# Column-pass weight tiling changed to two-row-block by 512-column tiles, with a reordered tail and evacuation, plus regrouped matmuls in the feature-major up projection

A Trainium2 kernel in Tile, reviewed for correctness before it was run.

## The reference

~~~python
import math
import jax, jax.numpy as jnp
from jax import lax
import numpy as np
D_MODEL = 2048
BATCH = 1
SEQ = 256
DEPTH = 2
N_HEADS = 32
N_KV_HEADS = 4
HEAD_DIM = D_MODEL // N_HEADS
GROUP = N_HEADS // N_KV_HEADS
Q_DIM = N_HEADS * HEAD_DIM
KV_DIM = N_KV_HEADS * HEAD_DIM
D_FF = 4 * D_MODEL
WINDOW = 128
MOBA_BLOCK = 256
MOBA_TOPK = 3
MOBA_Q_CHUNK = 16
N_A_LAYERS = (DEPTH + 1) // 2
N_B_LAYERS = DEPTH - N_A_LAYERS
RMS_EPS = 1e-6
NEG_INF = -1e30
kernel_name = "yoco_swa_sink_moba_hybrid"
def rmsnorm(x, g):
    xf = x.astype(jnp.float32)
    y = xf * lax.rsqrt(jnp.mean(xf * xf, axis=-1, keepdims=True) + RMS_EPS)
    return (y * g.astype(jnp.float32)).astype(x.dtype)
def alibi_slopes(n):
    return jnp.exp2(-8.0 * jnp.arange(1, n + 1, dtype=jnp.float32) / n)
def sq_relu_mlp(x, w_up, w_down):
    h = jax.nn.relu(x @ w_up)
    return (h * h) @ w_down
def sliding_window_sink_attention(q, k, v, sinks, slopes):
    B, T, H, dh = q.shape
    nb = T // WINDOW
    qb = q.reshape(B, nb, WINDOW, N_KV_HEADS, GROUP, dh)
    kb = k.reshape(B, nb, WINDOW, N_KV_HEADS, dh)
    vb = v.reshape(B, nb, WINDOW, N_KV_HEADS, dh)
    def with_prev(a):
        prev = jnp.concatenate([jnp.zeros_like(a[:, :1]), a[:, :-1]], axis=1)
        return jnp.concatenate([prev, a], axis=2)
    kk, vv = with_prev(kb), with_prev(vb)
    s = jnp.einsum('bnqkgd,bnskd->bkgnqs', qb, kk).astype(jnp.float32) * (1.0 / math.sqrt(dh))
    qi = jnp.arange(WINDOW)[:, None] + WINDOW
    si = jnp.arange(2 * WINDOW)[None, :]
    dist = qi - si
    band = (dist >= 0) & (dist < WINDOW)
    n_idx = jnp.arange(nb)[:, None, None]
    mask = band[None] & ((n_idx > 0) | (si[None] >= WINDOW))
    bias = -slopes[:, :, None, None, None] * dist.astype(jnp.float32)[None, None, None]
    s = jnp.where(mask, s + bias, NEG_INF)
    sink = jnp.broadcast_to(sinks.astype(jnp.float32).reshape(N_KV_HEADS, GROUP, 1, 1, 1),
                            s.shape[:-1] + (1,))
    p = jax.nn.softmax(jnp.concatenate([s, sink], axis=-1), axis=-1)[..., :-1]
    o = jnp.einsum('bkgnqs,bnskd->bnqkgd', p.astype(v.dtype), vv)
    return o.reshape(B, T, H * dh)
def moba_shared_kv_side(x, kv_norm, w_kv_shared):
    B, T, _ = x.shape
    kv = rmsnorm(x, kv_norm) @ w_kv_shared
    k, v = jnp.split(kv, [KV_DIM], axis=-1)
    nblk = -(-T // MOBA_BLOCK)
    pad = nblk * MOBA_BLOCK - T
    def blocks(a):
        a = jnp.pad(a.reshape(B, T, N_KV_HEADS, HEAD_DIM), ((0, 0), (0, pad), (0, 0), (0, 0)))
        return a.reshape(B, nblk, MOBA_BLOCK, N_KV_HEADS, HEAD_DIM).transpose(0, 3, 1, 2, 4)
    kblk, vblk = blocks(k), blocks(v)
    counts = jnp.clip(T - jnp.arange(nblk) * MOBA_BLOCK, 1, MOBA_BLOCK).astype(jnp.float32)
    kmean = (kblk.astype(jnp.float32).sum(axis=3) / counts[:, None]).astype(k.dtype)
    return kblk, vblk, kmean
def moba_attention(q, kblk, vblk, kmean, slopes):
    B, T, H, dh = q.shape
    nblk = kblk.shape[2]
    ks = min(MOBA_TOPK, nblk)
    scale = 1.0 / math.sqrt(dh)
    q5 = q.reshape(B, T, N_KV_HEADS, GROUP, dh)
    gate = jnp.einsum('btkgd,bknd->bkgtn', q5, kmean).astype(jnp.float32)
    qblock = jnp.arange(T) // MOBA_BLOCK
    past = jnp.arange(nblk)[None, :] < qblock[:, None]
    gate = jnp.where(past, gate, NEG_INF)
    _, idx = lax.top_k(gate, ks)
    valid = idx < qblock[:, None]
    nc = T // MOBA_Q_CHUNK
    q_c = q5.reshape(B, nc, MOBA_Q_CHUNK, N_KV_HEADS, GROUP, dh).transpose(1, 0, 3, 4, 2, 5)
    idx_c = jnp.moveaxis(idx.reshape(B, N_KV_HEADS, GROUP, nc, MOBA_Q_CHUNK, ks), 3, 0)
    val_c = jnp.moveaxis(valid.reshape(B, N_KV_HEADS, GROUP, nc, MOBA_Q_CHUNK, ks), 3, 0)
    t0s = jnp.arange(nc, dtype=jnp.int32) * MOBA_Q_CHUNK
    b_ix = jnp.arange(B)[:, None, None, None, None]
    kv_ix = jnp.arange(N_KV_HEADS)[None, :, None, None, None]
    slopes4 = slopes[:, :, None, None]
    slopes5 = slopes[:, :, None, None, None]
    blk_pos = jnp.arange(MOBA_BLOCK)
    def step(args):
        qc, ic, vc, t0 = args
        pos_t = t0 + jnp.arange(MOBA_Q_CHUNK)
        k_sel = kblk[b_ix, kv_ix, ic]
        v_sel = vblk[b_ix, kv_ix, ic]
        s_sel = jnp.einsum('bkgqd,bkgqjsd->bkgqjs', qc, k_sel).astype(jnp.float32) * scale
        dist_sel = (pos_t[:, None, None] - (ic[..., None] * MOBA_BLOCK + blk_pos)).astype(jnp.float32)
        s_sel = jnp.where(vc[..., None], s_sel - slopes5 * dist_sel, NEG_INF)
        s_sel = s_sel.reshape(B, N_KV_HEADS, GROUP, MOBA_Q_CHUNK, ks * MOBA_BLOCK)
        j0 = t0 // MOBA_BLOCK
        k_own = lax.dynamic_index_in_dim(kblk, j0, axis=2, keepdims=False)
        v_own = lax.dynamic_index_in_dim(vblk, j0, axis=2, keepdims=False)
        dist_own = pos_t[:, None] - (j0 * MOBA_BLOCK + blk_pos)[None, :]
        s_own = jnp.einsum('bkgqd,bksd->bkgqs', qc, k_own).astype(jnp.float32) * scale
        s_own = jnp.where(dist_own >= 0, s_own - slopes4 * dist_own.astype(jnp.float32), NEG_INF)
        p = jax.nn.softmax(jnp.concatenate([s_sel, s_own], axis=-1), axis=-1).astype(vblk.dtype)
        p_sel = p[..., :ks * MOBA_BLOCK].reshape(B, N_KV_HEADS, GROUP, MOBA_Q_CHUNK, ks, MOBA_BLOCK)
        p_own = p[..., ks * MOBA_BLOCK:]
        return (jnp.einsum('bkgqjs,bkgqjsd->bkgqd', p_sel, v_sel)
                + jnp.einsum('bkgqs,bksd->bkgqd', p_own, v_own))
    o = lax.map(step, (q_c, idx_c, val_c, t0s))
    return o.transpose(1, 0, 4, 2, 3, 5).reshape(B, T, H * dh)
def setup_inputs(seed: int = 0) -> dict:
    key = jax.random.key(seed)
    ks = jax.random.split(key, 16)
    f32 = jnp.float32
    def w(k, shape, fan_in):
        return jax.random.normal(k, shape, f32) * (fan_in ** -0.5)
    def gain(k, shape):
        return 1.0 + 0.05 * jax.random.normal(k, shape, f32)
    return {
        "x": jax.random.normal(ks[0], (BATCH, SEQ, D_MODEL), f32),
        "w_qkv_a": w(ks[1], (N_A_LAYERS, D_MODEL, Q_DIM + 2 * KV_DIM), D_MODEL),
        "sinks_a": 0.5 * jax.random.normal(ks[2], (N_A_LAYERS, N_HEADS), f32),
        "w_o_a": w(ks[3], (N_A_LAYERS, Q_DIM, D_MODEL), Q_DIM),
        "kv_norm": gain(ks[4], (D_MODEL,)),
        "w_kv_shared": w(ks[5], (D_MODEL, 2 * KV_DIM), D_MODEL),
        "w_q_b": w(ks[6], (N_B_LAYERS, D_MODEL, Q_DIM), D_MODEL),
        "w_o_b": w(ks[7], (N_B_LAYERS, Q_DIM, D_MODEL), Q_DIM),
        "norm_attn_pre": gain(ks[8], (DEPTH, D_MODEL)),
        "norm_attn_post": gain(ks[9], (DEPTH, D_MODEL)),
        "norm_mlp_pre": gain(ks[10], (DEPTH, D_MODEL)),
        "norm_mlp_post": gain(ks[11], (DEPTH, D_MODEL)),
        "w_up": w(ks[12], (DEPTH, D_MODEL, D_FF), D_MODEL),
        "w_down": w(ks[13], (DEPTH, D_FF, D_MODEL), D_FF),
    }
def reference(x, w_qkv_a, sinks_a, w_o_a, kv_norm, w_kv_shared, w_q_b, w_o_b,
              norm_attn_pre, norm_attn_post, norm_mlp_pre, norm_mlp_post, w_up, w_down):
    B, T, _ = x.shape
    slopes = alibi_slopes(N_HEADS).reshape(N_KV_HEADS, GROUP)
    shared = None
    for l in range(DEPTH):
        h = rmsnorm(x, norm_attn_pre[l])
        if l < N_A_LAYERS:
            qkv = h @ w_qkv_a[l]
            q, k, v = jnp.split(qkv, [Q_DIM, Q_DIM + KV_DIM], axis=-1)
            mix = sliding_window_sink_attention(
                q.reshape(B, T, N_HEADS, HEAD_DIM),
                k.reshape(B, T, N_KV_HEADS, HEAD_DIM),
                v.reshape(B, T, N_KV_HEADS, HEAD_DIM),
                sinks_a[l], slopes) @ w_o_a[l]
        else:
            j = l - N_A_LAYERS
            q = (h @ w_q_b[j]).reshape(B, T, N_HEADS, HEAD_DIM)
            kblk, vblk, kmean = shared
            mix = moba_attention(q, kblk, vblk, kmean, slopes) @ w_o_b[j]
        x = x + rmsnorm(mix, norm_attn_post[l])
        h = rmsnorm(x, norm_mlp_pre[l])
        x = x + rmsnorm(sq_relu_mlp(h, w_up[l], w_down[l]), norm_mlp_post[l])
        if l == N_A_LAYERS - 1:
            shared = moba_shared_kv_side(x, kv_norm, w_kv_shared)
    return x
_drawn_inputs = setup_inputs
def setup_inputs(seed=0):
    import zlib
    import numpy as np
    out = dict(_drawn_inputs(seed))
    spreads = {}
    factors = {}
    for name, (base, spread) in spreads.items():
        noise = np.random.default_rng([zlib.crc32(name.encode()), seed]).standard_normal(out[name].shape)
        drawn = base * np.exp(spread * noise) if base else spread * noise
        out[name] = __import__('jax').numpy.asarray(drawn.astype(out[name].dtype))
    for name, factor in factors.items():
        out[name] = (out[name] * factor).astype(out[name].dtype)
    return out
~~~

## The kernel before

This version passed the check below.

~~~python
from contextlib import ExitStack
import numpy as np
import concourse.bass as bass
import concourse.tile as tile
from concourse import mybir
from concourse.masks import make_identity
from concourse._compat import with_exitstack
F32 = mybir.dt.float32
F32R = mybir.dt.float32r
BF16 = mybir.dt.bfloat16
AF = mybir.ActivationFunctionType
ALU = mybir.AluOpType
AX = mybir.AxisListType
P = 128
T = 256
NH = 2
D = 2048
KT = D // P
H = 32
HKV = 4
G = H // HKV
HD = 64
KVD = HKV * HD
FF = 8192
FB = 2048
EPS = 1e-6
STAG = 5
RBUFS = 3
WBUFS = 6
SCORES = (3, 6)
TURNS = ((11, 12), (16, 18))
MIX = 3
WARM = 16
X1_AT = 2
SLOPES = [float(s) for s in np.exp2(-8.0 * np.arange(1, H + 1, dtype=np.float32) / H).astype(np.float32)]
MASKED = -1e32
@with_exitstack
def trunk(ctx: ExitStack, tc: tile.TileContext, x, w_qkv_a, sinks_a, w_o_a, kv_norm, w_kv_shared,
          w_q_b, w_o_b, n_attn_pre, n_attn_post, n_mlp_pre, n_mlp_post, w_up, w_down, out):
    nc = tc.nc
    pool = ctx.enter_context(tc.tile_pool(name="pool", bufs=1))
    psum = ctx.enter_context(tc.tile_pool(name="psum", bufs=4, space=bass.MemoryType.PSUM))
    def bank(tag, name):
        return psum.tile([P, 512], F32, tag=tag, name=name)
    nc.scalar.preload_act_table_set("natural_log_exp_and_others")
    xs = [pool.tile([P, D], F32, tag="res", bufs=2, name=f"x{hf}") for hf in range(NH)]
    def load_x(hf):
        for c in range(4):
            cs = slice(c * 512, (c + 1) * 512)
            nc.sync.dma_start(xs[hf][:, cs], x[0, hf * P:(hf + 1) * P, cs])
    load_x(0)
    ident = pool.tile([P, P], F32, name="ident")
    make_identity(nc, ident)
    warm = bank("a", "warm")
    for i in range(WARM):
        nc.tensor.transpose(warm[:, :P], ident, ident)
    eps = pool.tile([P, 1], F32, name="eps")
    nc.vector.memset(eps, EPS)
    gcol = pool.tile([P, 5 * KT], F32, name="gcol")
    def load_gains(i0, gains):
        n = len(gains) * KT
        raw = pool.tile([n, P], F32, name=f"graw{i0}")
        for i, g in enumerate(gains):
            nc.scalar.dma_start(raw[i * KT:(i + 1) * KT], g.rearrange("(k p) -> k p", p=P))
        ps = bank("b", "gps")
        nc.tensor.transpose(ps[:, :n], raw, ident[:n, :n])
        nc.vector.tensor_copy(gcol[:, i0 * KT:i0 * KT + n], ps[:, :n])
    load_gains(0, [n_attn_pre[0]])
    near = pool.tile([P, T], F32, name="near")
    full = pool.tile([P, T], F32, name="full")
    nc.gpsimd.iota(full, pattern=[[1, T]], base=-P, channel_multiplier=-1,
                   allow_small_or_imprecise_dtypes=True)
    nc.gpsimd.affine_select(out=full, in_=full, pattern=[[-1, T]], compare_op=ALU.is_ge, fill=MASKED,
                            base=P, channel_multiplier=1)
    nc.gpsimd.affine_select(out=near, in_=full, pattern=[[1, T]], compare_op=ALU.is_ge, fill=MASKED,
                            base=-1, channel_multiplier=-1)
    sink = pool.tile([P, H], F32, name="sink")
    nc.gpsimd.dma_start(sink, bass.AP(tensor=sinks_a.tensor, offset=sinks_a.offset, ap=[[0, P], [1, H]]))
    def weights(src, shape, gain=None):
        raw = pool.tile([P, *shape], F32, tag="raw", bufs=RBUFS, name="raw")
        hi = pool.tile([P, *shape], F32R, tag="hi", bufs=WBUFS, name="hi")
        lo = pool.tile([P, *shape], F32R, tag="lo", bufs=WBUFS, name="lo")
        nc.sync.dma_start(raw, src)
        if gain is None:
            nc.scalar.activation(hi, raw, AF.Copy)
            nc.vector.tensor_sub(lo, raw, hi.bitcast(F32))
        else:
            for i in range(shape[0]):
                c = gain[0] * KT + gain[1] + i
                g = gcol[:, c:c + 1]
                nc.scalar.activation(hi[:, i], raw[:, i], AF.Copy, scale=g)
                nc.vector.scalar_tensor_tensor(lo[:, i], raw[:, i], g, hi[:, i].bitcast(F32),
                                               op0=ALU.mult, op1=ALU.subtract)
        return hi, lo
    def rows(w, k0, nk, c0, nc_):
        return w[k0 * P:(k0 + nk) * P, c0:c0 + nc_].rearrange("(k p) n -> p k n", p=P)
    def rstd_of(parts):
        s = pool.tile([P, 6], F32, tag="stat", bufs=12, name="stat")
        nc.vector.reduce_sum(s[:, 0:1], parts, axis=AX.X)
        nc.scalar.activation(s[:, 1:2], s[:, 0:1], AF.Ln, bias=eps, scale=1.0 / D)
        nc.scalar.activation(s[:, 2:3], s[:, 1:2], AF.Exp, scale=-0.5)
        nc.vector.tensor_scalar(s[:, 3:4], s[:, 0:1], 1.0 / D, EPS, op0=ALU.mult, op1=ALU.add)
        nc.vector.scalar_tensor_tensor(s[:, 4:5], s[:, 2:3], s[:, 2:3], s[:, 3:4], op0=ALU.mult, op1=ALU.mult)
        nc.vector.tensor_scalar(s[:, 4:5], s[:, 4:5], -0.5, 1.5, op0=ALU.mult, op1=ALU.add)
        nc.vector.tensor_mul(s[:, 5:6], s[:, 2:3], s[:, 4:5])
        return s[:, 5:6]
    def square_sum(acc, src):
        junk = pool.tile([P, 512], BF16, tag="junk", bufs=2, name="junk")
        nc.scalar.activation(junk, src, AF.Square, accum_out=acc)
    def parts_tile():
        return pool.tile([P, 4], F32, tag="parts", bufs=8, name="parts")
    turned = [None]
    def x_rstd(hf):
        a = parts_tile()
        with tc.issue_after(turned[0]):
            for c in range(4):
                square_sum(a[:, c:c + 1], xs[hf][:, c * 512:(c + 1) * 512])
        return rstd_of(a)
    def add_normed(hf, ug, parts, each):
        r = rstd_of(parts)
        for c in range(4):
            cs = slice(c * 512, (c + 1) * 512)
            nc.vector.scalar_tensor_tensor(xs[hf][:, cs], ug[:, cs], r, xs[hf][:, cs], op0=ALU.mult, op1=ALU.add)
            each(hf, c)
    def to_T(dst, name):
        def each(hf, c):
            if not dst:
                dst.extend(act_tiles("x", name))
            pt = bank("b", f"pt{c}")
            for j in range(4):
                k = 4 * c + j
                nc.tensor.transpose(pt[:, j * P:(j + 1) * P], xs[hf][:, k * P:(k + 1) * P], ident)
            pt4 = pt.rearrange("p (j t) -> p j t", t=P)
            hi = dst[c][:, :, hf * P:(hf + 1) * P]
            turned[0] = nc.scalar.activation(hi, pt4, AF.Copy).ins
            nc.vector.tensor_sub(dst[c][:, :, T + hf * P:T + (hf + 1) * P], pt4, hi.bitcast(F32))
        return each
    def act_tiles(tag, name):
        return [pool.tile([P, 4, 2 * T], F32R, tag=tag, bufs=4, name=f"{name}{i}") for i in range(4)]
    def halves(tiles, k, hf):
        t = tiles[k // 4][:, k % 4]
        return t[:, hf * P:(hf + 1) * P], t[:, T + hf * P:T + (hf + 1) * P]
    def mm_tok(ps, xh, xl, wh, wl, first, last):
        nc.tensor.matmul(ps, xh, wh, start=first, stop=False)
        nc.tensor.matmul(ps, xh, wl, start=False, stop=False)
        nc.tensor.matmul(ps, xl, wh, start=False, stop=last)
    def head_proj(xT, w, c0, gi, second=None):
        acc = [bank("a", f"kv{hf}") for hf in range(NH)]
        def step(hf, i, hl):
            for j in range(2):
                k = 2 * i + j
                mm_tok(acc[hf], *halves(xT, k, hf), hl[0][:, j], hl[1][:, j], k == 0, k == KT - 1)
        n = KT // 2
        head = []
        for i in range(min(STAG, n)):
            head.append(weights(rows(w, 2 * i, 2, c0, 512), (2, 512), (gi, 2 * i)))
            step(0, i, head[i])
            if second and i == X1_AT:
                second()
        for i, hl in enumerate(head):
            step(1, i, hl)
        for i in range(STAG, n):
            hl = weights(rows(w, 2 * i, 2, c0, 512), (2, 512), (gi, 2 * i))
            for hf in range(NH):
                step(hf, i, hl)
        return acc
    def kv_evac(acc, r):
        ks = pool.tile([P, HKV, 2, T], F32R, tag="k", bufs=1, name="ks")
        vs = []
        pk = bank("b", "pk")
        for hf in range(NH):
            kt = pool.tile([P, KVD], F32, tag="kb", bufs=4, name="ktok")
            nc.scalar.activation(kt, acc[hf][:, :KVD], AF.Copy, scale=r[hf])
            v = pool.tile([P, HKV, 2, HD], F32R, tag="v", bufs=2, name="vs")
            src = acc[hf][:, KVD:].rearrange("p (g d) -> p g d", d=HD)
            nc.scalar.activation(v[:, :, 0, :], src, AF.Copy, scale=r[hf])
            nc.vector.scalar_tensor_tensor(v[:, :, 1, :], src, r[hf], v[:, :, 0, :].bitcast(F32),
                                           op0=ALU.mult, op1=ALU.subtract)
            vs.append(v)
            for j in range(2):
                nc.tensor.transpose(pk[:, j * T + hf * P:j * T + (hf + 1) * P], kt[:, j * P:(j + 1) * P], ident)
        for g in range(HKV):
            a = slice((g % 2) * HD, (g % 2) * HD + HD)
            b = slice(HD - (g % 2) * HD, P - (g % 2) * HD)
            src = pk[a, (g // 2) * T:(g // 2 + 1) * T]
            nc.scalar.activation(ks[a, g, 0], src, AF.Copy)
            nc.scalar.activation(ks[b, g, 0], src, AF.Copy)
            nc.vector.tensor_sub(ks[a, g, 1], src, ks[a, g, 0].bitcast(F32))
            nc.vector.tensor_sub(ks[b, g, 1], src, ks[a, g, 0].bitcast(F32))
        return ks, vs
    def q_proj(xT, w, g, gi):
        acc = [bank("a", f"q{i}") for i in range(2)]
        for i in range(KT // 2):
            hi, lo = weights(rows(w, 2 * i, 2, g * 512, 512), (2, 512), (gi, 2 * i))
            for j in range(2):
                k = 2 * i + j
                t = xT[k // 4][:, k % 4]
                for f in range(4):
                    o = acc[f // 2][:, (f % 2) * T:(f % 2 + 1) * T]
                    fs = slice(f * P, (f + 1) * P)
                    nc.tensor.matmul(o, hi[:, j, fs], t[:, :T], start=(k == 0 and f % 2 == 0), stop=False,
                                     skip_group_check=True)
                    nc.tensor.matmul(o, hi[:, j, fs], t[:, T:], start=False, stop=False, skip_group_check=True)
                    nc.tensor.matmul(o, lo[:, j, fs], t[:, :T], start=False, stop=(k == KT - 1),
                                     skip_group_check=True)
                rounds(1)
        qs = []
        for f in range(4):
            src = acc[f // 2][:, (f % 2) * T:(f % 2 + 1) * T]
            q = pool.tile([P, 2, T], F32R, tag="q", bufs=4, name=f"qs{f}")
            for e in range(2):
                a = slice(e * HD, e * HD + HD)
                b = slice(HD - e * HD, P - e * HD)
                nc.scalar.activation(q[a, e], src[a], AF.Copy, scale=0.125)
                nc.vector.scalar_tensor_tensor(q[b, e], src[a], 0.125, q[a, e].bitcast(F32),
                                               op0=ALU.mult, op1=ALU.subtract)
            qs.append(q)
        return qs
    agenda, clock = [], [0]
    def plan(after, fn):
        agenda.append((clock[0] + after, len(agenda), fn))
    def rounds(n):
        for _ in range(n):
            clock[0] += 1
            due = sorted(e for e in agenda if e[0] <= clock[0])
            for e in due:
                agenda.remove(e)
                e[2]()
    def attention(g, qs, ks, vs, oT, dist, with_sink, r, std):
        def scores(qb, hp):
            nk = P * (qb + 1)
            if hp == 0:
                pr[qb] = pool.tile([P, G, T], F32, tag="acc", bufs=2, name="pr")
                st[qb] = pool.tile([P, 5, G], F32, tag="st", bufs=4, name="st")
            ps = bank("b", "sc")
            biases = []
            for e in range(2):
                h = 2 * hp + e
                gh = g * G + h
                o = ps[:, e * T:(e + 1) * T]
                lhs = qs[hp][:, e, qb * P:(qb + 1) * P]
                bias = pool.tile([P, T], F32, tag="bias", bufs=4, name="bias")
                nc.gpsimd.tensor_scalar(bias[:, :nk], dist[:, T - nk:], std[qb], SLOPES[gh], op0=ALU.mult, op1=ALU.mult)
                nc.tensor.matmul(o, lhs, ks[:, g, 0], start=True, stop=False)
                nc.tensor.matmul(o, lhs, ks[:, g, 1], start=False, stop=True)
                biases.append(bias)
            for e, bias in enumerate(biases):
                h = 2 * hp + e
                gh = g * G + h
                o = ps[:, e * T:e * T + nk]
                nc.vector.tensor_tensor_reduce(pr[qb][:, h, :nk], o, bias[:, :nk], r[qb],
                                               sink[:, gh:gh + 1] if with_sink else MASKED,
                                               ALU.add, ALU.max, st[qb][:, 0, h:h + 1])
        def softmax(qb):
            nk = P * (qb + 1)
            mx, nmax, ssum, es, rs = (st[qb][:, i] for i in range(5))
            nc.vector.tensor_scalar(nmax, mx, -1.0, None, op0=ALU.mult)
            if with_sink:
                nc.vector.tensor_sub(es, sink[:, g * G:(g + 1) * G], mx)
                nc.scalar.activation(es, es, AF.Exp)
            for h in range(G):
                p = pr[qb][:, h, :nk]
                nc.scalar.activation(p, p, AF.Exp, bias=nmax[:, h:h + 1], accum_out=ssum[:, h:h + 1])
            if with_sink:
                nc.vector.tensor_add(ssum, ssum, es)
            nc.vector.reciprocal(rs, ssum)
            for h in range(G):
                p = pr[qb][:, h, :nk]
                if h % 4 == 0:
                    nc.scalar.activation(p, p, AF.Copy, scale=rs[:, h:h + 1])
                else:
                    nc.vector.tensor_scalar(p, p, rs[:, h:h + 1], None, op0=ALU.mult)
        def turn(qb, b, kb):
            pt = bank("b", "pT")
            for j in range(4):
                nc.tensor.transpose(pt[:, j * P:(j + 1) * P], pr[qb][:, 4 * b + j, kb * P:(kb + 1) * P], ident)
            ph = pool.tile([P, 512], F32R, tag="pT", bufs=4, name="ph")
            pl = pool.tile([P, 512], F32R, tag="pT", bufs=4, name="pl")
            nc.scalar.activation(ph, pt, AF.Copy)
            nc.vector.tensor_sub(pl, pt, ph.bitcast(F32))
            pT[qb, b, kb] = ph, pl
        def mix(qb, b):
            po = bank("b", "po")
            for kb in range(qb + 1):
                ph, pl = pT.pop((qb, b, kb))
                v = vs[kb][:, g].rearrange("p a d -> p (a d)")
                nc.tensor.matmul(po, v, ph, start=(kb == 0), stop=False)
                nc.tensor.matmul(po, v, pl, start=False, stop=(kb == qb))
            po4 = po.rearrange("p (a e t) -> p a e t", e=2, t=P)
            tmp = pool.tile([P, 2, P], F32, tag="kb", bufs=4, name="otmp")
            o = pool.tile([P, 2, P], F32, tag="kb", bufs=4, name="ofull")
            for e in range(2):
                a = slice(e * HD, e * HD + HD)
                c = slice(HD - e * HD, P - e * HD)
                nc.scalar.activation(tmp[a], po4[c, :, e], AF.Copy)
                nc.vector.tensor_add(o[a], po4[a, :, e], tmp[a])
            hi = oT[g][:, 2 * b:2 * b + 2, qb * P:(qb + 1) * P]
            lo = oT[g][:, 2 * b:2 * b + 2, T + qb * P:T + (qb + 1) * P]
            nc.scalar.activation(hi, o, AF.Copy)
            nc.gpsimd.tensor_sub(lo, o, hi.bitcast(F32))
        pr, st, pT = {}, {}, {}
        for qb in range(2):
            for hp in range(G // 2):
                plan(SCORES[qb] + hp, lambda qb=qb, hp=hp: scores(qb, hp))
            plan(SCORES[qb] + G // 2, lambda qb=qb: softmax(qb))
            for b in range(2):
                for kb in range(qb + 1):
                    plan(TURNS[qb][b] + kb, lambda qb=qb, b=b, kb=kb: turn(qb, b, kb))
                plan(TURNS[qb][b] + qb + MIX, lambda qb=qb, b=b: mix(qb, b))
    def col_pass(xT, w, r0, p, tag, ahead, evac, between=None):
        ps = [[bank(tag, f"o{hf}{c}") for c in range(2)] for hf in range(NH)]
        def step(hf, k, hl):
            for c in range(2):
                cs = slice(c * 512, (c + 1) * 512)
                mm_tok(ps[hf][c], *halves(xT, k, hf), hl[0][:, cs], hl[1][:, cs], k == 0, k == KT - 1)
        tail = []
        for k in range(KT):
            r = r0 + k * P
            hl = weights(w[r:r + P, p * 1024:(p + 1) * 1024], (1024,))
            step(0, k, hl)
            rounds(1)
            if k < KT - ahead:
                step(1, k, hl)
                rounds(1)
            else:
                tail.append((k, hl))
        for c in range(2):
            evac(0, 2 * p + c, ps[0][c])
        if between:
            between()
        for k, hl in tail:
            step(1, k, hl)
        for c in range(2):
            evac(1, 2 * p + c, ps[1][c])
    def o_proj(oT, w, gain, each):
        grow = gain_row(gain)
        ug = accumulators("ug")
        parts = [parts_tile() for _ in range(NH)]
        def evac(hf, c, ps):
            cs = slice(c * 512, (c + 1) * 512)
            square_sum(parts[hf][:, c:c + 1], ps)
            nc.vector.tensor_mul(ug[hf][:, cs], ps, grow[:, cs])
        col_pass(oT, w, 0, 0, "a", 1, evac)
        col_pass(oT, w, 0, 1, "a", STAG, evac, lambda: add_normed(0, ug[0], parts[0], each))
        add_normed(1, ug[1], parts[1], each)
    def mlp(xT, wu, wd, gi, gain, r_of, each):
        grow = gain_row(gain)
        acc = accumulators("mlp")
        parts = [parts_tile() for _ in range(NH)]
        r = rb = None
        nb = FF // FB
        for fb in range(nb):
            hT = act_tiles("o", f"h{fb}")
            for j in range(4):
                c0 = fb * FB + j * 512
                if fb == 0 and j == 0:
                    u = head_proj(xT, wu, c0, gi)
                    r = [r_of(hf) for hf in range(NH)]
                    rb = over_partitions(r)
                    up_tok(u, r, hT[j])
                else:
                    up_feat(xT, wu, c0, gi, rb, hT[j], "b" if j % 2 == 0 else "a")
            def evac(hf, c, ps, fb=fb):
                a = acc[hf][:, c * 512:(c + 1) * 512]
                if fb == 0:
                    nc.scalar.activation(a, ps, AF.Copy)
                else:
                    nc.vector.tensor_add(a, ps, a)
                if fb == nb - 1:
                    square_sum(parts[hf][:, c:c + 1], a)
                    nc.gpsimd.tensor_mul(a, a, grow[:, c * 512:(c + 1) * 512])
            last = fb == nb - 1
            col_pass(hT, wd, fb * FB, 0, "b", 1, evac)
            col_pass(hT, wd, fb * FB, 1, "a", STAG if last else 1, evac,
                     (lambda: add_normed(0, acc[0], parts[0], each)) if last else None)
        add_normed(1, acc[1], parts[1], each)
    def over_partitions(r):
        pr = bank("b", "rbp")
        for hf in range(NH):
            w = pool.tile([P, P], F32, tag="rw", bufs=2, name="rw")
            nc.vector.tensor_copy(w, r[hf].to_broadcast([P, P]))
            nc.tensor.transpose(pr[:, hf * P:(hf + 1) * P], w, ident)
        rb = pool.tile([P, T], F32, tag="rb", bufs=1, name="rb")
        nc.vector.tensor_copy(rb, pr[:, :T])
        return rb
    def up_tok(acc, r, hT):
        for hf in range(NH):
            h = pool.tile([P, 512], F32, tag="pT", bufs=4, name="htok")
            nc.scalar.activation(h, acc[hf], AF.Relu, scale=r[hf])
            nc.vector.tensor_mul(h, h, h)
            pt = bank("b", "hpt")
            for j in range(4):
                nc.tensor.transpose(pt[:, j * P:(j + 1) * P], h[:, j * P:(j + 1) * P], ident)
            pt4 = pt.rearrange("p (j t) -> p j t", t=P)
            hi = hT[:, :, hf * P:(hf + 1) * P]
            nc.scalar.activation(hi, pt4, AF.Copy)
            nc.vector.tensor_sub(hT[:, :, T + hf * P:T + (hf + 1) * P], pt4, hi.bitcast(F32))
    def up_feat(xT, w, c0, gi, rb, hT, tag):
        acc = [bank(tag, f"u{f}") for f in range(4)]
        for i in range(KT // 2):
            hi, lo = weights(rows(w, 2 * i, 2, c0, 512), (2, 512), (gi, 2 * i))
            for f in range(4):
                fs = slice(f * P, (f + 1) * P)
                for j in range(2):
                    k = 2 * i + j
                    t = xT[k // 4][:, k % 4]
                    nc.tensor.matmul(acc[f], hi[:, j, fs], t, start=(k == 0), stop=False, skip_group_check=True)
                    nc.tensor.matmul(acc[f][:, :T], lo[:, j, fs], t[:, :T], start=False, stop=(k == KT - 1),
                                     skip_group_check=True)
        for f in range(4):
            s = pool.tile([P, T], F32, tag="kb", bufs=4, name="us")
            h = pool.tile([P, T], F32, tag="kb", bufs=4, name="uh")
            nc.scalar.activation(s, acc[f][:, T:], AF.Copy)
            nc.vector.tensor_add(s, acc[f][:, :T], s)
            nc.gpsimd.tensor_mul(s, s, rb)
            nc.vector.scalar_tensor_tensor(h, s, 0.0, s, op0=ALU.max, op1=ALU.mult)
            nc.scalar.activation(hT[:, f, :T], h, AF.Copy)
            nc.vector.tensor_sub(hT[:, f, T:], h, hT[:, f, :T].bitcast(F32))
    def gain_row(g):
        t = pool.tile([P, D], F32, tag="k", bufs=1, name="grow")
        nc.scalar.dma_start(t, bass.AP(tensor=g.tensor, offset=g.offset, ap=[[0, P], [1, D]]))
        return t
    def accumulators(name):
        return [pool.tile([P, D], F32, tag="acc", bufs=2, name=f"{name}{hf}") for hf in range(NH)]
    def store(hf, c):
        cs = slice(c * 512, (c + 1) * 512)
        nc.sync.dma_start(out[0, hf * P:(hf + 1) * P, cs], xs[hf][:, cs])
    xT = []
    turn_x = to_T(xT, "xa0")
    for c in range(4):
        turn_x(0, c)
    def second_half():
        load_x(1)
        load_gains(1, [n_mlp_pre[0], kv_norm, n_attn_pre[1], n_mlp_pre[1]])
        for c in range(4):
            turn_x(1, c)
    layers = [(w_qkv_a[0], D, 0, w_qkv_a[0], 0, True, near, w_o_a[0]),
              (w_kv_shared, 0, 2, w_q_b[0], 3, False, full, w_o_b[0])]
    for layer, (w_kv, c_kv, g_kv, w_q, g_q, with_sink, dist, w_o) in enumerate(layers):
        kv = head_proj(xT, w_kv, c_kv, g_kv, second_half if layer == 0 else None)
        r = [x_rstd(hf) for hf in range(NH)]
        std = []
        for hf in range(NH):
            s = pool.tile([P, 1], F32, tag="std", bufs=2, name="std")
            nc.vector.reciprocal(s, r[hf])
            std.append(s)
        ks, vs = kv_evac(kv, r)
        oT = act_tiles("o", f"o{layer}")
        for g in range(HKV):
            attention(g, q_proj(xT, w_q, g, g_q), ks, vs, oT, dist, with_sink, r, std)
        xT = []
        o_proj(oT, w_o, n_attn_post[layer], to_T(xT, f"xm{layer}"))
        xm, xT = xT, []
        mlp(xm, w_up[layer], w_down[layer], 1 + 3 * layer, n_mlp_post[layer], x_rstd,
            to_T(xT, "xa1") if layer == 0 else store)
_INS = ["x", "w_qkv_a", "sinks_a", "w_o_a", "kv_norm", "w_kv_shared", "w_q_b", "w_o_b", "norm_attn_pre",
        "norm_attn_post", "norm_mlp_pre", "norm_mlp_post", "w_up", "w_down"]
_OUTS = [((1, T, D), "float32")]
def kernel(**inputs):
    import concourse.bacc as _bacc
    from concourse.bass_utils import run_bass_kernel_spmd as _run
    nc = _bacc.Bacc("TRN2", target_bir_lowering=False, num_devices=1)
    arrays, args = {}, []
    for name in _INS:
        a = np.ascontiguousarray(inputs[name])
        arrays[f"in_{name}_dram"] = a
        args.append(nc.dram_tensor(f"in_{name}_dram", a.shape, mybir.dt.from_np(a.dtype), kind="ExternalInput").ap())
    for i, (shape, dtype) in enumerate(_OUTS):
        dt = mybir.dt.from_np(np.dtype(dtype))
        args.append(nc.dram_tensor(f"out_{i}_dram", shape, dt, kind="ExternalOutput").ap())
    with tile.TileContext(nc) as tc:
        trunk(tc, *args)
    r = _run(nc, [arrays], core_ids=[0])
    return r.results[0]["out_0_dram"]
~~~

## The change

The change makes `col_pass` load each weight tile as two 128-row blocks by 512 columns instead of one block by 1024, so that one tile feeds a single PSUM bank per token half. The last tiles are ordered by column, so in the staggered tail the first column of the second half can be evacuated while the second column is still being multiplied. In `up_feat` the high-part matmuls of a weight tile are issued together for each slice `f`, followed by the low-part ones of that slice. The arithmetic is meant to stay the same.

~~~diff
--- before.py
+++ after.py
@@ -308,31 +308,34 @@
                     plan(TURNS[qb][b] + kb, lambda qb=qb, b=b, kb=kb: turn(qb, b, kb))
                 plan(TURNS[qb][b] + qb + MIX, lambda qb=qb, b=b: mix(qb, b))
     def col_pass(xT, w, r0, p, tag, ahead, evac, between=None):
         ps = [[bank(tag, f"o{hf}{c}") for c in range(2)] for hf in range(NH)]
-        def step(hf, k, hl):
-            for c in range(2):
-                cs = slice(c * 512, (c + 1) * 512)
-                mm_tok(ps[hf][c], *halves(xT, k, hf), hl[0][:, cs], hl[1][:, cs], k == 0, k == KT - 1)
+        def step(hf, i, c, hl):
+            for j in range(2):
+                k = 2 * i + j
+                mm_tok(ps[hf][c], *halves(xT, k, hf), hl[0][:, j], hl[1][:, j], k == 0, k == KT - 1)
+        n = KT // 2
+        late = (ahead + 1) // 2
+        tiles = [(i, c) for i in range(n - late) for c in range(2)]
+        tiles += [(i, c) for c in range(2) for i in range(n - late, n)]
         tail = []
-        for k in range(KT):
-            r = r0 + k * P
-            hl = weights(w[r:r + P, p * 1024:(p + 1) * 1024], (1024,))
-            step(0, k, hl)
+        for t, (i, c) in enumerate(tiles):
+            hl = weights(rows(w, r0 // P + 2 * i, 2, p * 1024 + c * 512, 512), (2, 512))
+            step(0, i, c, hl)
             rounds(1)
-            if k < KT - ahead:
-                step(1, k, hl)
+            if t < len(tiles) - ahead:
+                step(1, i, c, hl)
                 rounds(1)
             else:
-                tail.append((k, hl))
+                tail.append((i, c, hl))
         for c in range(2):
             evac(0, 2 * p + c, ps[0][c])
         if between:
             between()
-        for k, hl in tail:
-            step(1, k, hl)
-        for c in range(2):
-            evac(1, 2 * p + c, ps[1][c])
+        for i, c, hl in tail:
+            step(1, i, c, hl)
+            if i == n - 1:
+                evac(1, 2 * p + c, ps[1][c])
     def o_proj(oT, w, gain, each):
         grow = gain_row(gain)
         ug = accumulators("ug")
         parts = [parts_tile() for _ in range(NH)]
@@ -402,12 +405,14 @@
             for f in range(4):
                 fs = slice(f * P, (f + 1) * P)
                 for j in range(2):
                     k = 2 * i + j
-                    t = xT[k // 4][:, k % 4]
-                    nc.tensor.matmul(acc[f], hi[:, j, fs], t, start=(k == 0), stop=False, skip_group_check=True)
-                    nc.tensor.matmul(acc[f][:, :T], lo[:, j, fs], t[:, :T], start=False, stop=(k == KT - 1),
+                    nc.tensor.matmul(acc[f], hi[:, j, fs], xT[k // 4][:, k % 4], start=(k == 0), stop=False,
                                      skip_group_check=True)
+                for j in range(2):
+                    k = 2 * i + j
+                    nc.tensor.matmul(acc[f][:, :T], lo[:, j, fs], xT[k // 4][:, k % 4, :T], start=False,
+                                     stop=(k == KT - 1), skip_group_check=True)
         for f in range(4):
             s = pool.tile([P, T], F32, tag="kb", bufs=4, name="us")
             h = pool.tile([P, T], F32, tag="kb", bufs=4, name="uh")
             nc.scalar.activation(s, acc[f][:, T:], AF.Copy)
~~~

## The check

The check is the build for the chip, then a run in the instruction-level simulator with its race detector on. The run must end, and the outputs must be finite and agree with the reference within bounds. The ways it can end:

A. it passes
B. a data race: two accesses to the same memory (SBUF, PSUM or DRAM) that nothing orders, a PSUM bank conflict among them
C. a semaphore race: a wait that different increments can meet, or an increment or clear that is not ordered with a wait and can change what the wait sees
D. deadlock or hang: instructions wait on each other for ever, whether the build finds the cycle, the simulator stops, or the run times out
E. NaN or inf turns up in an output or on the way
F. wrong values: finite, but they differ from the reference by more than the check allows
G. a read of memory that was never written or still holds another tile's data, or an access out of bounds
H. the build refuses the kernel: no space, an operand or instruction that the hardware rules do not allow, or a check of the builder such as low-precision accumulation
I. the chip stops the program with an error

## The review, before the run

**Tail and evacuation of `col_pass` (least trusted).** The old code evacuated the second half unconditionally with `for c in range(2): evac(1, 2 * p + c, ps[1][c])`. The new code evacuates only inside `for i, c, hl in tail:`, under `if i == n - 1:`. Column c of half 1 is therefore evacuated only if tile (7, c) is in `tail`.

- `ahead = STAG = 5`: `late = 3`. The first ten tiles are i = 0..4 with both columns, then (5,0) (6,0) (7,0) (5,1) (6,1) (7,1). The tail is t = 11..15, which is (6,0) (7,0) (5,1) (6,1) (7,1). Both (7,0) and (7,1) are in it, so both evacuations run.
- `ahead = 1`: `late = 1`. The tiles end with (7,0) at t = 14 and (7,1) at t = 15. The test `t < len(tiles) - ahead` is 14 < 15, so (7,0) does its half-1 step at once and never enters `tail`. The tail is only (7,1), and `evac(1, 2 * p, ps[1][0])` is never called.

`ahead = 1` is used by `col_pass(oT, w, 0, 0, "a", 1, evac)` in `o_proj`, by the first pass of every `mlp` block, and by the second pass of all but the last block.

**Consequence in layer 0 `o_proj`.** The evacuation for half 1, column 0 is the only writer of `parts[1][:, 0:1]` (through `square_sum`) and of `ug[1][:, 0:512]`. Both stay unwritten. `add_normed(1, ug[1], parts[1], each)` then calls `rstd_of`, whose `nc.vector.reduce_sum(s[:, 0:1], parts, axis=AX.X)` reads all four columns. Column 0 was never written by this tile.

The `parts` tag has eight slots, and only the two `x_rstd` tiles came before. The bytes are either fresh memory, which the simulator fills with NaN, or those of an earlier `parts` tile. The next reader, `scalar_tensor_tensor(xs[hf][:, cs], ug[:, cs], r, ...)`, takes `ug[1][:, 0:512]`. Its slot under tag "acc" last held a `pr` tile. The MLP accumulators would have the same hole.

**Checked and found sound:**
- Weight addressing: `rows(w, r0 // P + 2 * i, 2, p * 1024 + c * 512, 512)`; r0 is a multiple of 2048, and i = 0..7 covers 16 row blocks.
- Tile size: (2, 512) holds the same 4 KiB per partition as (1024,), so the raw/hi/lo slots are unchanged.
- Weight slots: at most five tail tiles of `WBUFS = 6` are held, as before.
- Accumulation: each bank sees i = 0..7 in order, with `start` at k = 0 and `stop` at k = 15. There is one group per bank.
- PSUM slots: four banks of one tag are used. First writes now go ps00, ps10, ps01, ps11, but all four fit in `bufs=4`, so there is no cycle. The unread `ps[1][0]` is released after its last matmul.
- Round clock: 31 rounds for `ahead = 1`, as before. `oT[3]` is first read at t = 12, after 24 rounds. The last mix of group 3 is due at 18 + 1 + 3 = 22, so its writes are traced first. `oT[2]` is read after 16 rounds and needs 14; `oT[1]` is read after 8 and needs 6.
- `up_feat`: the first high matmul starts the whole 512-column bank before any low matmul adds to it. Only the order of summation changes.
- Semaphores: Tile generates all of them, and none is written by hand.

**How it shows first.** The build has no operand or space problem. The run reaches the first `add_normed(1, ...)` and reads a `parts` column that no instruction of this tile wrote. The simulator either reports the uninitialised or stale read or carries NaN onward. Finite wrong values would need both stale reads to be accepted.

Chances: A 2, B 2, C 1, D 2, E 22, F 4, G 65, H 1, I 1.

Forecast: G

## The result

The version read memory that it had not written, or went out of bounds.

~~~text
RuntimeError: Attempt to read data for sbuf tensor parts_2189 (id: 293) accessed memory that's partially uninitialized
~~~

## The repair

A later version passed the same check. Against the failing version:

~~~diff
--- before.py
+++ after.py
@@ -309,11 +309,13 @@
                 plan(TURNS[qb][b] + qb + MIX, lambda qb=qb, b=b: mix(qb, b))
     def col_pass(xT, w, r0, p, tag, ahead, evac, between=None):
         ps = [[bank(tag, f"o{hf}{c}") for c in range(2)] for hf in range(NH)]
+        n = KT // 2
         def step(hf, i, c, hl):
             for j in range(2):
                 k = 2 * i + j
                 mm_tok(ps[hf][c], *halves(xT, k, hf), hl[0][:, j], hl[1][:, j], k == 0, k == KT - 1)
-        n = KT // 2
+            if i == n - 1:
+                evac(hf, 2 * p + c, ps[hf][c])
         late = (ahead + 1) // 2
         tiles = [(i, c) for i in range(n - late) for c in range(2)]
         tiles += [(i, c) for c in range(2) for i in range(n - late, n)]
@@ -327,14 +329,10 @@
                 rounds(1)
             else:
                 tail.append((i, c, hl))
-        for c in range(2):
-            evac(0, 2 * p + c, ps[0][c])
         if between:
             between()
         for i, c, hl in tail:
             step(1, i, c, hl)
-            if i == n - 1:
-                evac(1, 2 * p + c, ps[1][c])
     def o_proj(oT, w, gain, each):
         grow = gain_row(gain)
         ug = accumulators("ug")
@@ -343,7 +341,7 @@
             cs = slice(c * 512, (c + 1) * 512)
             square_sum(parts[hf][:, c:c + 1], ps)
             nc.vector.tensor_mul(ug[hf][:, cs], ps, grow[:, cs])
-        col_pass(oT, w, 0, 0, "a", 1, evac)
+        col_pass(oT, w, 0, 0, "a", 2, evac)
         col_pass(oT, w, 0, 1, "a", STAG, evac, lambda: add_normed(0, ug[0], parts[0], each))
         add_normed(1, ug[1], parts[1], each)
     def mlp(xT, wu, wd, gi, gain, r_of, each):
~~~

## Which parts matter

Each of these was run through the same check:

- the repair without its part at lines 346 to 346 (from `col_pass(oT, w, 0, 0, "a", 1, evac)`) of the failing version: passed the check
- only the part of the repair at lines 330 to 331 (from `for c in range(2):`) of the failing version: was refused by the build ("  line 474, in kernel: with tile.TileContext(nc) as tc:")
- only the part of the repair at lines 336 to 337 (from `if i == n - 1:`) of the failing version: was refused by the build ("  line 474, in kernel: with tile.TileContext(nc) as tc:")
- only the part of the repair at lines 346 to 346 (from `col_pass(oT, w, 0, 0, "a", 1, evac)`) of the failing version: read memory that it had not written, or went out of bounds ("RuntimeError: Attempt to read data for sbuf tensor mlp1_3174 (id: 456) accessed memory that's potentially conflicting with /   - ug1_2187 (line 429, id: 291)")
- the repair without its part at lines 316 to 316 (from `n = KT // 2`) of the failing version: was refused by the build ("  line 473, in kernel: with tile.TileContext(nc) as tc:")
- the repair without its part at lines 330 to 331 (from `for c in range(2):`) of the failing version: gave wrong values ("output 0 (1, 256, 2048): relative error 1.410e-01 (under 2e-2 is asked for); farthest at (0, 120, 270): -4.011868476867676 for -1.840686321258545")

## Why

**The fault.** The failing `col_pass` evacuates the second token half only inside the tail loop:

`for i, c, hl in tail:` / `step(1, i, c, hl)` / `if i == n - 1: evac(1, 2 * p + c, ps[1][c])`

That needs both last tiles, (7, 0) and (7, 1), to be in `tail`. Before the change one tile covered both columns and the evacuation was unconditional, so `ahead = 1` was sound. Now a tile covers one column.

With `ahead = 1`, `late` is 1 and `tiles` ends with (7, 0) at t = 14 and (7, 1) at t = 15. The test `t < len(tiles) - ahead` is 14 < 15, so (7, 0) takes `step(1, i, c, hl)` in the main loop and never enters `tail`. `evac(1, 2 * p, ps[1][0])` is not called.

**How the message comes about.** In `o_proj`, pass 0 (`ahead = 1`) skips `evac(1, 0)` and runs `evac(1, 1)`. Pass 1 (`STAG`) has both last tiles in its tail and runs columns 2 and 3. So `parts[1]` has three of four columns written.

`add_normed(1, ug[1], parts[1], each)` calls `rstd_of`, whose `nc.vector.reduce_sum(s[:, 0:1], parts, axis=AX.X)` reads all four. That fits "partially uninitialized" for `parts_2189`. Only the two `x_rstd` tiles preceded this pair in an eight-slot tag, which fits bytes never written rather than stale ones. `ug[1][:, 0:512]` is unwritten too, but is read later in the code.

**The same hole in `mlp`.** Pass 0 of every block skips `evac(1, 0)`, and pass 1 of the first three blocks skips `evac(1, 2)`. The run with only `col_pass(oT, w, 0, 0, "a", 2, evac)` shows it. With `ahead = 2` both last tiles are in the tail, `o_proj` is whole, and the stop moves to `mlp1_3174`, conflicting with `ug1_2187`.

By code order the first such read is in the last block. There `evac(1, 2)` reaches `nc.vector.tensor_add(a, ps, a)` over columns of `a` that no earlier block wrote. The message does not name the instruction.

**What cures it.** The repair calls `evac(hf, 2 * p + c, ps[hf][c])` inside `step`, when `i == n - 1`. Each (half, column) has exactly one step with i = 7, in the main loop or in the tail, so each evacuation runs once for any `ahead`. This is a cure, not a silencing. `between` still runs after both half-0 evacuations.

The part at line 316, which puts the call in `step`, is necessary: without it the build refuses, and by the code nothing is evacuated in that version. Deleting the old half-0 loop is necessary too. Without that deletion half 0 is evacuated twice, and `tensor_add` in `mlp` adds each later block twice. The result was a relative error of 1.410e-01, farthest at token 120, which lies in half 0. Either deletion alone leaves one half with no evacuation and is refused.

Moving `n` only places it before `step`. The `1` to `2` in `o_proj` is not part of the cure, since the repair without it passed.

**Not settled.** The build's reason for its refusals is cut off. A tile that is read but never written would explain them. Keeping the old tail test and removing only the deletion at lines 336 to 337 from the repair was not run.

## On a chip

By the code it would do harm on a chip: the PSUM result of half 1's skipped column is dropped, and whatever lies in SBUF enters the row statistic and `ug` or `acc`, so tokens 128 to 255 come out wrong. The code has nothing that would stop the program there. No chip run is shown.

## The review in hindsight

The forecast was right. What decided it was running the tail test for both values of `ahead` instead of only the staggered one: "The test `t < len(tiles) - ahead` is 14 < 15, so (7,0) does its half-1 step at once and never enters `tail`." It then followed the missing call to its reader, the `reduce_sum` over `parts`, which is the tensor the tool named. Its remark that the MLP accumulators have the same hole was borne out by the run that changed only the `o_proj` argument.

One point was left looser than it had to be. It gave the bytes as "either fresh memory" or "those of an earlier `parts` tile", though its own count of two earlier tiles in eight slots leaned towards fresh memory. The 22 for NaN was generous for a simulator that stops at such a read.

## What to carry to other kernels

When a tile is reshaped so that it covers one column where it used to cover two, recount every parameter that is measured in tiles, even if the number of tiles stays the same. Here `ahead = 1` used to cover both columns and afterwards covered only one.

When an unconditional action moves under a condition inside a loop over leftovers, enumerate for every argument passed by the callers which items reach that loop. Tie such an action to the step that finishes the work, and delete the old call: the run that kept both evacuated half 0 twice and gave wrong values.
